# A change to a kernel

A Trainium2 kernel in raw Bass. Each change is traced through the code before it is run; then its result is given, and at the end why.

## The inputs

From the reference program:

~~~python
D_MODEL = 1024
BATCH = 1
SEQ = 512
DEPTH = 2
DEC_BATCH = 8
DEC_SEQ = 1
PAST_LEN = 2048
PAGE_SIZE = 128
N_A = DEPTH // 2
N_B = DEPTH - N_A
RWKV_HEAD = 64
RWKV_H = D_MODEL // RWKV_HEAD
DECAY_LORA = 64
AAA_LORA = 64
N_MIX = 6
GN_EPS = 64e-5
MLA_H = 8
QK_NOPE = 128
QK_ROPE = 64
V_HEAD = 128
Q_LORA = 384
KV_LORA = 256
ROPE_THETA = 10000.0
ATTN_SCALE = (QK_NOPE + QK_ROPE) ** -0.5
Q_BLOCK = 128
EPS = 1e-6
kernel_name = "yoco_rwkv7_mla_step"
_drawn_inputs = setup_inputs
def setup_inputs(seed: int = 0) -> dict:
    key = jax.random.key(seed)
    ks = iter(jax.random.split(key, 64))
    def nrm(shape, scale=1.0):
        return jax.random.normal(next(ks), shape, jnp.float32) * scale
    D = D_MODEL
    n_pages = PAST_LEN // PAGE_SIZE
    n_used = DEC_BATCH * n_pages
    n_phys = n_used + n_used // 4
    page_table = jax.random.permutation(next(ks), n_phys)[:n_used].reshape(DEC_BATCH, n_pages).astype(jnp.int32)
    H, K = RWKV_H, RWKV_HEAD
    return {
        "x_prompt": nrm((BATCH, SEQ, D)),
        "x_sample": nrm((DEC_BATCH, DEC_SEQ, D)),
        "c_prompt": nrm((BATCH, D)),
        "c_sample": nrm((DEC_BATCH, D)),
        "state_wkv": nrm((N_A, DEC_BATCH, H, K, K), 0.3),
        "state_shift": nrm((N_A, DEC_BATCH, D)),
        "cache_kv_latent": nrm((n_phys, PAGE_SIZE, KV_LORA)),
        "cache_k_rope": nrm((n_phys, PAGE_SIZE, QK_ROPE)),
        "page_table": page_table,
        "ada_w": nrm((DEPTH, D, 3 * D), 0.5 * D ** -0.5),
        "ada_b": nrm((DEPTH, 3 * D), 0.02),
        "norm_pre": 1.0 + nrm((DEPTH, D), 0.02),
        "norm_post": 1.0 + nrm((DEPTH, D), 0.02),
        "a_mu": jax.random.uniform(next(ks), (N_A, N_MIX, D), jnp.float32),
        "a_w_in": nrm((N_A, 4, D, D), D ** -0.5),
        "a_w0": -2.0 + nrm((N_A, D), 0.5),
        "a_w1": nrm((N_A, D, DECAY_LORA), D ** -0.5),
        "a_w2": nrm((N_A, DECAY_LORA, D), 0.5 * DECAY_LORA ** -0.5),
        "a_a0": nrm((N_A, D), 0.3),
        "a_a1": nrm((N_A, D, AAA_LORA), D ** -0.5),
        "a_a2": nrm((N_A, AAA_LORA, D), 0.5 * AAA_LORA ** -0.5),
        "a_k_k": 0.85 + nrm((N_A, D), 0.02),
        "a_k_a": 1.0 + nrm((N_A, D), 0.02),
        "a_r_k": nrm((N_A, H, K), 0.1),
        "a_gn_w": 1.0 + nrm((N_A, D), 0.02),
        "a_gn_b": nrm((N_A, D), 0.02),
        "a_w_out": nrm((N_A, D, D), D ** -0.5),
        "kv_ada_w": nrm((D, 2 * D), 0.5 * D ** -0.5),
        "kv_ada_b": nrm((2 * D,), 0.02),
        "kv_norm": 1.0 + nrm((D,), 0.02),
        "kv_w_a": nrm((D, KV_LORA + QK_ROPE), D ** -0.5),
        "kv_a_norm": 1.0 + nrm((KV_LORA,), 0.02),
        "kv_w_b": nrm((KV_LORA, MLA_H, QK_NOPE + V_HEAD), KV_LORA ** -0.5),
        "b_w_in": nrm((N_B, D, Q_LORA + MLA_H * V_HEAD), D ** -0.5),
        "b_q_norm": 1.0 + nrm((N_B, Q_LORA), 0.02),
        "b_w_q": nrm((N_B, Q_LORA, MLA_H, QK_NOPE + QK_ROPE), Q_LORA ** -0.5),
        "b_w_out": nrm((N_B, MLA_H * V_HEAD, D), (MLA_H * V_HEAD) ** -0.5),
    }
def setup_inputs(seed=0):
    import zlib
    import numpy as np
    out = dict(_drawn_inputs(seed))
    spreads = {}
    factors = {'norm_post': 4.63, 'a_gn_w': 6.062, 'a_gn_b': 6.429, 'kv_norm': 3.155, 'b_q_norm': 6.515}
    for name, (base, spread) in spreads.items():
        noise = np.random.default_rng([zlib.crc32(name.encode()), seed]).standard_normal(out[name].shape)
        drawn = base * np.exp(spread * noise) if base else spread * noise
        out[name] = __import__('jax').numpy.asarray(drawn.astype(out[name].dtype))
    for name, factor in factors.items():
        out[name] = (out[name] * factor).astype(out[name].dtype)
    return out
~~~

## The kernel

This version passes the check below. Parts that the changes do not touch are left out, as marked.

~~~python
from contextlib import ExitStack
import numpy as np
import concourse.bass as bass
from concourse import mybir
F32 = mybir.dt.float32
I32 = mybir.dt.int32
ALU = mybir.AluOpType
ACT = mybir.ActivationFunctionType
AX_X = mybir.AxisListType.X
P = 128
D = 1024
KT = D // P
T = 512
NS = 8
N = T + NS
HALF = N // 2
HD = 64
PAIRS = D // P
C = 64
# ... lines 20 to 26 stand in the diff
EPS = 1e-6
H = 8
NOPE = 128
ROPE = 64
# ... lines 31 to 52 left out
ARENA = 10060
G32 = 32
def build(nc, d, o):
    ctx = ExitStack()
    with ctx:
        def sb(name, shape, dt=F32):
            return ctx.enter_context(nc.sbuf_tensor(name, shape, dt))
        def sem(name):
            return ctx.enter_context(nc.semaphore(name))
# ... lines 62 to 83 left out
        cutA = cutter(arena, ARENA)
        cutX = cutter(ring[:, 2, :], 4096)
        cut0 = cutter(R0[:, :, :].rearrange("p a b -> p (a b)"), KT * N)
# ... lines 87 to 95 stand in the diff
        lora2 = cutA(2 * P).rearrange("p (s e) -> p s e", s=2)
        stat = arena[:, ARENA - N:ARENA]
        Sout = cutA(P)
        AR = [cutA(2 * T).rearrange("p (a c t) -> p a c t", a=2, c=NCH) for _ in range(2)]
        Vt = cutA(T).rearrange("p (t x) -> p t x", t=TT)
        pc = cutA(2 * NCH).rearrange("p (s c) -> p s c", s=2)
        Sall = cutA((NCH - 1) * C).rearrange("p (c i) -> p c i", c=NCH - 1)
        HY = cutA(2 * T)
        Hs, Zt = (HY[:, T * i:T * i + T].rearrange("p (b t) -> p b t", b=BLK) for i in range(2))
# ... lines 105 to 111 stand in the diff
        sg, aT = wa[:, 0, :], wa[:, 1, :]
        cum, cumx = cut2(N), sg
# ... lines 114 to 116 left out
        gT = [cut2(N) for _ in range(2)]
        bon = [cut2(N) for _ in range(2)]
        BKt = cutA(2 * T)
        Bt, Kt_ = BKt[:, 0:T], BKt[:, T:2 * T]
        AX = BKt.rearrange("p (b x) -> p b x", b=BLK)
        WU = cutA(2 * T)
# ... lines 123 to 128 stand in the diff
        def inputs_of(cp):
            return HY.rearrange("p (q c x) -> p q c x", q=2 * TT, c=2)[:, :, cp, :]
# ... lines 131 to 133 left out
        pj = ctx.enter_context(nc.psum_tensor("pj", [P, 2, 2, 512], F32))
        bk = ctx.enter_context(nc.psum_tensor("bk", [P, 4, 512], F32))
# ... lines 136 to 141 left out
        Y = XM[:, 3, :, :]
# ... lines 143 to 146 left out
        SQ = R2[:, :, :]
# ... lines 148 to 214 left out
        s_mask = sem("masks_loaded")
# ... lines 216 to 219 left out
        s_bz = sem("ada_banks_cleared")
# ... lines 221 to 223 left out
        s_adr, s_adt = sem("ada_rows_stored"), sem("ada_rows_turned")
# ... lines 225 to 237 left out
        s_dve, s_act, s_pool = sem("dve_steps"), sem("act_steps"), sem("pool_steps")
# ... lines 239 to 245 left out
        s_M = sem("chunk_products_done")
        s_Me = sem("chunk_products_masked")
        s_Z = sem("inverse_z_product")
# ... lines 249 to 254 stand in the diff
        s_WU = sem("inverse_times_operands")
        s_WUa = sem("inverse_products_by_act")
# ... lines 257 to 376 left out
            def mark(ins, s=None):
                s = own if s is None else s
                count[id(s)] = count.get(id(s), 0) + 1
                ins.then_inc(s, 1)
                return s, count[id(s)]
            def then(ins, s=None):
                eng.wait_ge(*mark(ins, s))
# ... lines 384 to 389 left out
        def _(sp):
            for name, dst in (("cT", cT[:, :, :]), ("ident", ident[:, :]), ("ones", ones[:, :]),
                              ("vecs", vecs[:, :, :]), ("adab", adab[:, :]),
                              ("sel", sel[:, :])):
                sp.dma_start(dst, d[name]).then_inc(s_const, 16)
# ... lines 395 to 431 left out
            for name, dst in (("cosT", cosT), ("sinT", sinT), ("cosN", cosN), ("sinN", sinN), ("kvg", kvg),
                              ("qng", qng), ("causal", causal)):
                sp.dma_start(dst, d[name]).then_inc(s_cb, 16)
# ... lines 435 to 453 left out
        def _(act):
            then, mark = counter(act, s_act)
# ... lines 456 to 462 stand in the diff
            act.dma_start(ptab[:, :], d["page_table"]).then_inc(s_pt, 16)
            act.dma_start(prow[:, :], d["prow"]).then_inc(s_pt, 16)
            def first_ada_rows(g):
# ... lines 466 to 468 left out
                mark(A(arow[g % 2], bk[:, g % 2, :], ACT.Identity), s_adr)
# ... lines 470 to 479 left out
            for k in range(KT // 2, KT):
                last = A(R1[:, k, 0:T], R1[:, k, 0:T], ACT.Identity, scale=A0[:, k, 0:1], bias=mod[:, M_SH0 + k, 0:1])
# ... lines 482 to 490 left out
            def prep(m, part):
# ... lines 492 to 527 left out
                if part == "cum":
                    act.wait_ge(s_pd, 5 * m + 1)
                    mark(A(ecum, cum, ACT.Exp, scale=-E05))
                    mark(A(einv, cum, ACT.Exp, scale=E05))
                    mark(A(cumx, cumx, ACT.Exp, scale=-E05), s_pa)
                if part == "tv":
                    act.wait_ge(s_pjm, NUSE * m + U_TV + 1)
                    mark(A(Vt.rearrange("p t x -> p (t x)"), pj[:, 0, 0, :], ACT.Identity), s_ra)
                if part == "tb":
# ... lines 537 to 539 left out
                    for a, q in ((0, Q_B), (1, Q_K)):
                        last = A(MM[:, :, q, :].rearrange("p (h t) x -> p t h x", h=2),
                                 pj[:, 1, a, :].rearrange("p (t h x) -> p t h x", t=TT, h=2), ACT.Identity)
# ... lines 543 to 545 left out
            def operands(m):
                act.wait_ge(s_AT, m + 1)
                act.wait_ge(s_M, 5 * m + 5)
                mark(A(AX.rearrange("p (h t) x -> p t h x", h=2)[:, :, :, 0:C],
# ... lines 550 to 555 stand in the diff
                act.wait_ge(s_HY, m + 1)
                mark(A(inputs_of(0), bk[:, 0, :].rearrange("p (q x) -> p q x", q=2 * TT), ACT.Identity), s_HYa)
            def ada_rows_between(m):
                act.wait_ge(s_ada_mm, ADA_FIRST + m + 1)
                mark(A(adarow, bk[:, 1, :], ACT.Identity), s_adr)
            def state_out(m):
# ... lines 562 to 564 left out
                mark(A(Sout[0:HD], bk[0:HD, 3, 0:P], ACT.Identity), s_Soa)
            def squares(m):
                act.wait_ge(s_gnd, m + 1)
                mark(A(ysq, yc, ACT.Square), s_gna)
# ... lines 569 to 572 left out
            for part in ("r", "k", "wa", "kk", "cum", "g", "v", "tv", "tb"):
                prep(0, part)
            for m in range(PAIRS):
                more = m + 1 < PAIRS
                operands(m)
# ... lines 578 to 583 stand in the diff
                    prep(m + 1, "g")
                ada_rows_between(m)
                if more:
                    prep(m + 1, "v")
                state_out(m)
                if more:
                    prep(m + 1, "tv")
                squares(m)
                deviations(m)
                if more:
                    prep(m + 1, "tb")
# ... lines 595 to 597 left out
            def ada_rows(i):
                act.wait_ge(s_wu, i + 1)
                mark(A(laterow, late_rows(i), ACT.Identity), s_lr)
            def ada_tiles(i):
                act.wait_ge(s_lt, i + 1)
                for t in range(ADA_MT):
                    n = ADA_MT * (LATE + i) + t
                    mark(A(mod[:, n, :], bk[:, 1, 9 * t:9 * t + 9], ACT.Identity, bias=adab[:, n:n + 1]), s_adb)
            act.wait_ge(s_dt, 1)
            mark(A(dturn[0:HD, 0:4, :], pj[0:HD, 0, 0, :].rearrange("p (q j) -> p q j", q=4), ACT.Identity))
            then(A(dturn[0:HD, 4:6, :], pj[0:HD, 0, 1, 0:256].rearrange("p (q j) -> p q j", q=2), ACT.Identity), s_dta)
            for hp in range(2):
                act.dma_start(dq[hp * HD:(hp + 1) * HD], dturn[0:HD, :, hp * HD:(hp + 1) * HD]).then_inc(s_dq, 16)
            def out_tile(layer, t):
                act.wait_ge(s_om, KT * layer + t + 1)
                if t < SPL:
                    ps, sq, y = pj[:, t % 2, 0, :], SQ[:, t, 0:T], Y[:, t, 0:T]
                else:
                    ps, sq, y = pjs[t % 2], two(SQ[:, t, :]), two(Y[:, t, :])
# ... lines 617 to 757 left out
        def _(pe):
# ... lines 759 to 774 left out
            for g in range(ADA_FIRST):
# ... lines 776 to 779 left out
                if g < 2:
                    pe.wait_ge(s_bz, 2)
# ... lines 782 to 801 left out
            def project(m, e, k0=0, k1=KT):
                s = e % 2
                if k0 == 0:
                    if m == 0:
                        if e == 3:
                            pe.wait_ge(s_xmp, 1)
                        else:
                            pe.wait_ge(s_xm, (4, 5, 3)[e])
                    if e == 0:
                        pe.wait_ge(s_pw[m % 2], 32 * (m // 2 + 1))
                        if m >= 2:
                            pe.wait_ge(s_ada_out, ADA_FIRST + m - 1)
                        if m >= 1:
                            pe.wait_ge(s_ra, 7 * m - 1)
                        else:
                            pe.wait_ge(s_hida, 2)
                    if e == 1 and m >= 1:
                        pe.wait_ge(s_ra, 7 * m)
                    if e == 2:
                        pe.wait_ge(s_rd, 3 * m + 1)
                    if e == 3:
                        pe.wait_ge(s_ra, 7 * m + 4)
                w = ring[:, m % 2, :].rearrange("p (e k c) -> p e k c", e=4, k=KT)
                for k in range(k0, k1):
                    for a in range(2):
                        last = mm(pj[:, s, a, 0:HALF], w[:, e, k, :], XM[:, e, k, a * HALF:(a + 1) * HALF],
                                  start=(k == 0), stop=(k == KT - 1))
                if k1 == KT:
                    last.then_inc(s_pjm, 1)
# ... lines 831 to 841 left out
            def head_sums(m, which):
# ... lines 843 to 848 left out
                for a in range(2):
                    for h in range(2):
                        r = slice(h * HD, (h + 1) * HD)
# ... lines 852 to 858 left out
            def turn_bk(m):
                pe.wait_ge(s_pd, 5 * m + 5)
                pe.wait_ge(s_rd, 3 * m + 3)
                for a, x in ((0, cum), (1, sqk)):
# ... lines 863 to 865 left out
            def chunk_products(m, half):
                v = m % 2
                b = 0 if half else 2
                if half == 1:
                    pe.wait_ge(s_pd, 5 * m + 3)
                    if m >= 1:
                        pe.wait_ge(s_HYa, m)
                        pe.wait_ge(s_adr, ADA_FIRST + m)
# ... lines 874 to 890 stand in the diff
                    last = tr(bk[:, 2, t * P:(t + 1) * P], AR[m % 2][:, 0, 2 * t:2 * t + 2, :].rearrange("p c t -> p (c t)"),
                              ident[:, :])
                last.then_inc(s_AT, 1)
# ... lines 894 to 905 stand in the diff
                for b in range(BLK):
                    h, t = b // TT, b % TT
                    for cp in range(2):
                        r = slice(cp * C, (cp + 1) * C)
                        last = mm(bk[r, 3, b * C:(b + 1) * C], MM[r, b, Q_AK, :], Vt[r, t, h * HD:(h + 1) * HD],
                                  start=True, stop=True)
# ... lines 912 to 931 stand in the diff
                    pe.wait_ge(s_HYd, m + 1)
                last = ada_half(bk[:, 1, :], ring[:, m % 2, :].rearrange("p (k e) -> p k e", k=KT), i)
                if i == 1:
                    last.then_inc(s_ada_mm, 1)
            def ada_turn(m):
                pe.wait_ge(s_adr, ADA_FIRST + m + 1)
                pe.wait_ge(s_ra, 7 * (m + 1) + 5 if m + 1 < PAIRS else 7 * (m + 1))
# ... lines 939 to 945 stand in the diff
                            r = slice(cp * C, (cp + 1) * C)
                            last = mm(bk[r, h, t * P:(t + 1) * P], Tt[r, h * TT + t, :], AX[r, h * TT + t, :],
                                      start=True, stop=True)
                    last.then_inc(s_WU, 1)
            def transition_products(m):
# ... lines 951 to 953 left out
                for t in range(TT):
                    for cp in range(2):
                        for h in range(2):
                            r, b = slice(cp * C, (cp + 1) * C), h * TT + t
                            last = mm(bk[h * HD:(h + 1) * HD, 2 + cp, t * P:(t + 1) * P], WUn[r, b, 0:C],
                                      MM[r, b, Q_RB:Q_B + 1, :].rearrange("p q x -> p (q x)"), start=True, stop=True)
                last.then_inc(s_RG, 1)
            def chunk_inputs(m):
                for n in range(2):
                    for t in range(TT):
                        for i in range(2):
                            for cp in range(2):
                                for h in range(2):
                                    r, b = slice(cp * C, (cp + 1) * C), h * TT + t
                                    vals = WUn[r, b, C:P] if i == 0 else Vt[r, t, h * HD:(h + 1) * HD]
                                    keys = MM[r, b, ((Q_B, Q_K), (Q_RB, Q_RK))[n][i], :]
                                    lhsT, rhs_ = (keys, vals) if n == 0 else (vals, keys)
                                    c0 = 256 * n + t * C
                                    last = mm(bk[h * HD:(h + 1) * HD, cp, c0:c0 + C], lhsT, rhs_,
# ... lines 973 to 976 left out
            def scan(m, ch):
# ... lines 978 to 981 left out
                else:
                    pe.wait_ge(s_Se, (NCH - 1) * m + ch - 1)
                c0 = ch % TT * P + C
# ... lines 985 to 988 left out
            def outputs(m, ch):
                for h in range(2):
                    r = slice(h * HD, (h + 1) * HD)
                    last = mm(bk[r, 2, ch * C:(ch + 1) * C], state(ch)[r], AR[m % 2][r, 1, ch, :], start=True, stop=True)
                if ch == NCH - 1:
                    last.then_inc(s_Y, 1)
            def norm_sums(m, n):
# ... lines 996 to 999 left out
                x = ysq if n else yc
                for h in range(2):
                    r = slice(h * HD, (h + 1) * HD)
                    last = mm(bk[r, 2, :], ones[r, 0:HD], x[r, :], start=True, stop=True)
                last.then_inc(s_gnp, 1)
            def turn_state(m):
                pe.wait_ge(s_Se, (NCH - 1) * (m + 1))
                tr(bk[0:HD, 3, 0:P], state(NCH), ident[:, :]).then_inc(s_So, 1)
            def arrived(n):
                pe.wait_ge(s_w[n % 3], 16 * (n // 3 + 1))
            def late_ada(i, i0, i1):
# ... lines 1011 to 1015 left out
                w = ring[:, n % 3, :].rearrange("p (k e) -> p k e", k=KT)
                for half in range(i0, i1):
# ... lines 1018 to 1024 stand in the diff
            head_sums(0, 0)
            project(0, 3)
            project(0, 2)
# ... lines 1028 to 1031 left out
            project(1, 0, 0, 4)
            for m in range(PAIRS):
                more = m + 1 < PAIRS
                chunk_products(m, 0)
                if more:
                    project(m + 1, 0, 4, 6)
# ... lines 1038 to 1040 left out
                if more:
                    project(m + 1, 0, 6, KT)
                for l in range(NLEV):
                    level_z(m, l)
                    if more:
                        if l == 0:
                            project(m + 1, 1, 0, KT // 2)
                        if l == 1:
                            project(m + 1, 1, KT // 2, KT)
                        if l == 2:
                            lora(m + 1)
# ... lines 1052 to 1062 stand in the diff
                if more:
                    project(m + 1, 2, 1, 2)
                transition_products(m)
                chunk_inputs(m)
                if more:
                    project(m + 1, 2, 2, 3)
                for ch in range(1, NCH):
                    scan(m, ch)
                    if ch >= 3:
                        outputs(m, ch - 2)
                    if ch <= 2:
                        ada_part(m, ch - 1)
                    elif more:
                        project(m + 1, 2, ch, ch + 1)
                outputs(m, NCH - 2)
                outputs(m, NCH - 1)
                if more:
# ... lines 1080 to 1083 left out
                if more:
                    turn_v(m + 1)
                norm_sums(m, 0)
                if m + 2 < PAIRS:
                    project(m + 2, 0, 0, 2)
# ... lines 1089 to 1268 left out
            for a in range(2):
                for h in range(H):
                    c0 = (a * H + h) * NS
# ... lines 1272 to 1294 left out
            def turn_cache(n):
# ... lines 1296 to 1305 left out
                for k in range(2):
                    c0 = (4 * g + 2 * k) * ROPE
# ... lines 1308 to 1401 left out
        def _(pool):
# ... lines 1403 to 1415 left out
            for m in range(PAIRS):
# ... lines 1417 to 1431 left out
                    if q < 7:
                        mark(last)
# ... lines 1434 to 1440 stand in the diff
                                     pc[:, v, :].unsqueeze(2).to_broadcast([P, NCH, C]), ALU.mult), s_Dg)
            bi = lambda q: dq[:, q, :].unsqueeze(1).to_broadcast([P, HD, HD])
            bj = lambda x: x.unsqueeze(2).to_broadcast([P, HD, HD])
# ... lines 1444 to 1477 left out
        def _(dve):
            then, mark = counter(dve, s_dve)
# ... lines 1480 to 1486 stand in the diff
                                     bk[:, 2 + g % 2, 0:36].rearrange("p (t n) -> p t n", n=9),
                                     adab[:, ADA_MT * g:ADA_MT * (g + 1)].unsqueeze(2).to_broadcast([P, ADA_MT, 9]),
# ... lines 1489 to 1494 left out
            then(V.tensor_tensor(R1[:, :, :], R0[:, :, :], stat.unsqueeze(1).to_broadcast([P, KT, N]), ALU.mult))
# ... lines 1496 to 1499 left out
            then(V.tensor_tensor(A0[:, :, :], A0[:, :, :],
                                 vecs[:, V_PRE0, :].unsqueeze(2).to_broadcast([P, KT, 9]), ALU.mult), s_a0)
# ... lines 1502 to 1507 left out
            mark(V.tensor_tensor(R2[:, :, 1:T], R1[:, :, 0:T - 1], R1[:, :, 1:T], ALU.subtract))
            mark(V.tensor_scalar(R2[:, :, 0:1], R1[:, :, 0:1], -1.0, None, ALU.mult))
            dve.wait_ge(s_l1, 32)
            then(V.tensor_tensor(R2[:, :, T:N], shin, R1[:, :, T:N], ALU.subtract), s_r2)
            then(V.tensor_copy(shout, R1[:, :, T - 1:N]), s_shout)
            for n, (e, dst) in enumerate(((4, 0), (5, 1), (2, 2), (0, 0), (1, 1))):
                if n >= 3:
                    dve.wait_ge(s_hid, n - 2)
                for k in range(KT):
                    last = V.scalar_tensor_tensor(XM[:, dst, k, :], R2[:, k, :], vecs[:, V_MU + e, k:k + 1],
# ... lines 1518 to 1523 left out
            def chunk(x):
                return x[:, 0:T].rearrange("p (c t) -> p c t", c=NCH)
            def prep(m, part):
                v = m % 2
                col = lambda n: vecs[:, n, m:m + 1]
                if part == "g":
                    dve.wait_ge(s_pa, 4 * m + 4)
                    if m >= 1:
                        dve.wait_ge(s_pp, 3 * m)
                        dve.wait_ge(s_pjm, NUSE * m)
# ... lines 1534 to 1540 stand in the diff
                    dve.wait_ge(s_pjm, NUSE * m + U_SS + 1)
                    then(V.tensor_scalar(two(sqk), pjs[0], 1e-24, None, ALU.max), s_rd)
                if part == "kk":
                    dve.wait_ge(s_pa, 4 * m + 2)
                    then(V.scalar_tensor_tensor(kkT, kT, col(V_KK), sqk, ALU.mult, ALU.mult), s_pd)
                if part == "rk":
                    dve.wait_ge(s_pp, 3 * m + 1)
                    then(V.scalar_tensor_tensor(tmb, rT, col(V_RK), kmT, ALU.mult, ALU.mult), s_pd)
                if part == "bon":
                    dve.wait_ge(s_pjm, NUSE * m + U_BO + 1)
                    dve.wait_ge(s_ra, 7 * m + 5)
                    then(V.tensor_tensor(two(bon[v]), pjs[1], two(vT), ALU.mult), s_rd)
                if part == "ar":
                    dve.wait_ge(s_pa, 4 * m + 3)
                    then(V.tensor_tensor(AR[v][:, 0, :, :], chunk(kkT), chunk(cumx), ALU.mult))
                    then(V.tensor_tensor(AR[v][:, 1, :, :], chunk(rT), chunk(ecum), ALU.mult))
                    then(V.tensor_copy(pc[:, v, :], ecum[:, C - 1:T:C]))
                if part == "bt":
                    dve.wait_ge(s_pp, 3 * m + 2)
                    then(V.tensor_tensor(Bt, bT[:, 0:T], einv[:, 0:T], ALU.mult))
                    then(V.tensor_tensor(Kt_, kmT[:, 0:T], einv[:, 0:T], ALU.mult), s_pd)
                if part == "bh":
                    pcb = pc[:, v, :].unsqueeze(2).to_broadcast([P, NCH, C])
                    then(V.tensor_tensor(chunk(cum), chunk(Bt), pcb, ALU.mult))
                    then(V.tensor_tensor(chunk(sqk), chunk(Kt_), pcb, ALU.mult), s_pd)
            def masks(m, half):
                if m == 0:
                    dve.wait_ge(s_store, 16)
                for h in range(2):
                    n = (0 if half else 2) + h
                    dve.wait_ge(s_M, 5 * m + 2 * (1 - half) + h + 1)
                    b0 = h * TT + 2 * half
                    then(V.tensor_tensor(MM[:, b0:b0 + 2, :, :].rearrange("p b (a q) t -> p b a (q t)", a=2)[:, :, :, 0:P],
                                         bk[:, n, :].rearrange("p (b a x) -> p b a x", b=2, a=2),
                                         maskM.rearrange("p (a x) -> p a x", a=2).unsqueeze(1).to_broadcast([P, 2, 2, P]),
                                         ALU.mult), s_Me)
            def level_one(m):
                dve.wait_ge(s_M, 5 * m + 5)
# ... lines 1579 to 1600 stand in the diff
            def tiles_of(cp, i):
                return bk[:, 2 + cp, :].rearrange("p (t x) -> p t x", t=TT)[:, :, i * C:(i + 1) * C]
            def transition(m):
                dve.wait_ge(s_Dg, m + 1)
                dve.wait_ge(s_RG, m + 1)
                for cp in range(2):
                    g, r = by_tile(GT)[:, :, cp, :], by_tile(AR[m % 2][:, 1, :, :])[:, :, cp, :]
                    mark(V.tensor_tensor(g, tiles_of(cp, 1), g, ALU.add))
                    last = V.tensor_tensor(r, tiles_of(cp, 0), r, ALU.add)
                    if cp == 0:
# ... lines 1611 to 1614 left out
            def scan(m, ch):
                dve.wait_ge(s_sc, (NCH - 1) * m + ch)
                if ch == 1:
                    dve.wait_ge(s_HYa, m + 1)
                    dve.wait_ge(s_HYd, m + 1)
                c0 = ch % TT * P + C
                then(V.tensor_tensor(Sall[:, ch - 1, :], bk[:, 3, c0:c0 + C], Hs[:, ch, :], ALU.add), s_Se)
            def ada_between(j):
                g = ADA_FIRST + j
                dve.wait_ge(s_adt, ADA_FIRST + j + 1)
                mark(V.tensor_tensor(mod[:, ADA_MT * g:ADA_MT * (g + 1), :],
                                     pj[:, 0, 1, 0:36].rearrange("p (t n) -> p t n", n=9),
                                     adab[:, ADA_MT * g:ADA_MT * (g + 1)].unsqueeze(2).to_broadcast([P, ADA_MT, 9]),
                                     ALU.add), s_ada_out)
            def add_outputs(m):
                dve.wait_ge(s_Y, m + 1)
                then(V.tensor_tensor(yc[:, C:T], bk[:, 2, C:T], yc[:, C:T], ALU.add), s_yc)
            def center(m):
                dve.wait_ge(s_gnp, 2 * m + 1)
                then(V.scalar_tensor_tensor(yc, bk[:, 2, :], -1.0 / HD, yc, ALU.mult, ALU.add), s_gnd)
            def finish(m):
                v = m % 2
                dve.wait_ge(s_gna, 2 * m + 2)
                then(V.tensor_tensor(yc, yc, ysq, ALU.mult))
                then(V.tensor_scalar(yc, yc, vecs[:, V_GNW, m:m + 1], vecs[:, V_GNB, m:m + 1], ALU.mult, ALU.add))
                then(V.tensor_tensor(yc, yc, bon[v][:, 0:T], ALU.add))
                then(V.tensor_tensor(R1[:, m, 0:T], yc, gT[v][:, 0:T], ALU.mult), s_yT)
            for part in ("cum", "ss", "kk", "ar", "bt", "g", "rk"):
                prep(0, part)
            masks(0, 1)
            prep(0, "bon")
            prep(0, "bh")
            for m in range(PAIRS):
                more = m + 1 < PAIRS
# ... lines 1649 to 1651 left out
                    finish(m - 1)
                for l in range(NLEV):
# ... lines 1654 to 1662 stand in the diff
                    scan(m, ch)
                    if more and ch in (1, 3, 4, 6, 7):
                        prep(m + 1, (None, "kk", None, "g", "ar", None, "bt", "rk")[ch])
                add_outputs(m)
                ada_between(m)
                if more:
                    masks(m + 1, 1)
                center(m)
                if more:
                    prep(m + 1, "bon")
                    prep(m + 1, "bh")
            finish(PAIRS - 1)
            bi = lambda q: dq[:, q, :].unsqueeze(1).to_broadcast([P, HD, HD])
            bj = lambda x: x.unsqueeze(2).to_broadcast([P, HD, HD])
# ... lines 1677 to 1683 left out
            then(V.tensor_tensor(Wd1, Sd, wr.unsqueeze(1).to_broadcast([P, HD, HD]), ALU.mult), s_dd)
# ... lines 1685 to 1856 left out
def host_layout(i):
# ... lines 1858 to 1898 left out
    r["w_q"] = np.stack([cols(wq[:, :, 0:NOPE].reshape(QL, H * NOPE), H * NOPE).reshape(P, QT * D),
                         cols(np.concatenate([pe.reshape(QL, -1), pe[:, :, swap].reshape(QL, -1)], 1), D).reshape(P, QT * D)])
    kvb = i["kv_w_b"]
    uk = kvb[:, :, 0:NOPE]
    r["uk"] = np.concatenate([uk.reshape(2, P, H * NOPE).transpose(1, 0, 2).reshape(P, -1),
# ... lines 1904 to 1910 left out
    inv = f(ROPE_THETA) ** (-np.arange(ROPE // 2, dtype=f) / f(ROPE // 2))
    pos = np.concatenate([np.arange(T), np.full(NS, PAST)]).astype(f)
    ang = pos[:, None] * inv[None, :]
    cs = np.concatenate([np.cos(ang), np.cos(ang)], 1).astype(f)
    sn = np.concatenate([-np.sin(ang), np.sin(ang)], 1).astype(f)
    r["cosT"], r["sinT"] = (np.concatenate([a.T, a.T], 0).copy() for a in (cs, sn))
    r["cosN"], r["sinN"] = (np.ascontiguousarray(np.concatenate([a, np.zeros((5 * P - N, ROPE), f)], 0)
                            .reshape(5, P, ROPE).transpose(1, 0, 2)) for a in (cs, sn))
    r["causal"] = np.where(np.arange(P)[None, :] <= np.arange(P)[:, None], 0, NEG).astype(f)
    r["prow"] = (np.arange(P) % 8).astype(f)[:, None]
    r["sel"] = (np.arange(P)[:, None] % G32 == np.arange(9)[None, :]).astype(f)
    r["dmask"] = np.concatenate([np.kron(np.eye(NS), np.ones((1, H))), np.zeros((P - NS, NS * H))], 0).astype(f)
# ... lines 1923 to 1933 stand in the diff
OUTS = {"shift": (P, KT, 1 + NS), "wkv_p": (2 * PAIRS, HD, HD), "wkv_s": (P, HD, HD), "ckv": (N, KVL),
        "kpe": (N, ROPE), "y": (P, KT, N)}
# ... lines 1936 to 1951 left out
~~~

## The check

Each version is built for the chip and then run in the instruction-level simulator with its race detector on. The run must end, and the outputs must be finite and agree with the reference within bounds. A version can fail by a data race, a semaphore race, a deadlock, NaN or inf, wrong values, a read of memory that it has not written, or a refusal by the build. The simulator fills memory that was never written with NaN and refuses most reads of bytes that still belong to an earlier tile.

## Change 1, to the kernel above

~~~diff
--- before.py
+++ after.py
@@ -20,7 +20,8 @@
 NCH = T // C
 TT = T // P
 BLK = 2 * TT
-LEVELS = (2, 4, 8, 16, 32)
+LEVELS = (2, 4, 8, 16)
+QC = 32
 NLEV = len(LEVELS)
 LORA = 64
 GN_EPS = 64e-5
@@ -87,9 +88,9 @@
         cut2 = cutter(R2[:, :, :].rearrange("p a b -> p (a b)"), KT * N)
         maskM = cutA(256)
         lowm = cutA(C)
-        lv1 = cutA(2 * C).rearrange("p (a t) -> p a t", a=2)
-        lvm = cutA(NLEV * C).rearrange("p (l t) -> p l t", l=NLEV)
-        id64 = cutA(C)
+        lv1 = cutA(2 * QC).rearrange("p (a t) -> p a t", a=2)
+        lvm = cutA(NLEV * QC).rearrange("p (l t) -> p l t", l=NLEV)
+        id64, idq = cutA(C), cutA(QC)
         scanm = cutA(N)
         omka, nw0, na0 = cutA(KT), cutA(KT), cutA(KT)
         lhid = cutA(N)
@@ -105,7 +106,8 @@
         GT, Tt = (cutA(BLK * C).rearrange("p (b t) -> p b t", b=BLK) for _ in range(2))
         MM = cutX(BLK * 384).rearrange("p (b q t) -> p b q t", b=BLK, q=6)
         Q_AB, Q_RB, Q_B, Q_AK, Q_RK, Q_K = range(6)
-        Mab, Tm = (cutX(BLK * C).rearrange("p (b t) -> p b t", b=BLK) for _ in range(2))
+        Mab = cutX(BLK * C).rearrange("p (b t) -> p b t", b=BLK)
+        Tq, Tm = (cutX(BLK * QC).rearrange("p (b t) -> p b t", b=BLK) for _ in range(2))
         adarow = Mab.rearrange("p b t -> p (b t)")
         rT, kT, vT, bT, kmT = (cut0(N) for _ in range(5))
         wa = cut0(2 * N).rearrange("p (a n) -> p a n", a=2)
@@ -123,6 +125,7 @@
         WUn = WU.rearrange("p (b x) -> p b x", b=BLK)
         arow = [ring[:, 2, 2048 + 512 * i:2560 + 512 * i] for i in range(2)]
         yc = Zt.rearrange("p b t -> p (b t)")
+        Zq = yc[:, 0:BLK * QC].rearrange("p (b t) -> p b t", b=BLK)
         ysq = WU[:, 0:T]
         def by_tile(x):
             return x.rearrange("p (t c) x -> p t c x", t=TT)
@@ -249,6 +252,7 @@
         s_Ze = sem("inverse_z_stored")
         s_T = sem("inverse_t_product")
         s_Te = sem("inverse_t_stored")
+        s_Tc = sem("inverse_corner_placed")
         s_AT = sem("a_turned")
         s_X = sem("value_products_done")
         s_AX = sem("a_and_values_stored")
@@ -456,7 +460,7 @@
             A = nc.scalar.activation
             nc.scalar.preload_act_table_set("natural_log_exp_and_others")
             for name, dst in (("scanm", scanm), ("maskM", maskM), ("lowm", lowm), ("lv1", lv1), ("lvm", lvm),
-                              ("id64", id64)):
+                              ("id64", id64), ("idq", idq)):
                 act.dma_start(dst, d[name]).then_inc(s_mask, 16)
             act.dma_start(lora1, d["lora1"]).then_inc(s_l1, 16)
             act.dma_start(shin, d["shiftT"]).then_inc(s_l1, 16)
@@ -550,6 +554,14 @@
                        bk[:, 2, :].rearrange("p (t h x) -> p t h x", t=TT, h=2), ACT.Identity), s_AX)
                 act.wait_ge(s_X, m + 1)
                 mark(A(AX[:, :, C:P], bk[:, 3, :].rearrange("p (b x) -> p b x", b=BLK), ACT.Identity), s_AX)
+            def corner(m):
+                act.wait_ge(s_Te, (NLEV + 2) * m + NLEV + 1)
+                for cp in range(2):
+                    lo = slice(cp * C, cp * C + QC)
+                    last = A(Tt[lo, :, 0:QC], Tq[lo], ACT.Identity)
+                    if cp == 0:
+                        mark(last)
+                mark(last, s_Tc)
             def chunk_inputs(m):
                 act.wait_ge(s_WU, 2 * m + 1)
                 mark(A(WU[:, 0:T], bk[:, 0, :], ACT.Copy, scale=-1.0), s_WUa)
@@ -578,6 +590,7 @@
                 if more:
                     for part in ("r", "k", "wa", "kk"):
                         prep(m + 1, part)
+                corner(m)
                 chunk_inputs(m)
                 if more:
                     prep(m + 1, "cum")
@@ -874,17 +887,23 @@
                 elif m >= 1:
                     pe.wait_ge(s_gna, 2 * m)
                     pe.wait_ge(s_Soa, m)
-                for i in range(2):
-                    for a, x in ((0, Bt), (1, Kt_)):
-                        for cp in range(2):
-                            ch = 2 * (2 * half + i) + cp
-                            for h in range(2):
-                                r = slice(h * HD, (h + 1) * HD)
-                                c0 = i * 256 + a * P
-                                last = mm(bk[cp * C:(cp + 1) * C, b + h, c0:c0 + P], x[r, ch * C:(ch + 1) * C],
-                                          AR[v][r, :, ch, :], start=True, stop=True)
-                                if i == 1 and a == 1 and cp == 1:
-                                    last.then_inc(s_M, 1)
+                halves = [(i, cp, h) for i in range(2) for cp in range(2) for h in range(2)]
+                for i, cp, h in halves:
+                    r, ch = slice(h * HD, (h + 1) * HD), 2 * (2 * half + i) + cp
+                    for q in range(2):
+                        p0 = cp * C + q * QC
+                        mm(bk[p0:p0 + QC, b + h, i * 256:i * 256 + QC], Bt[r, ch * C + q * QC:ch * C + (q + 1) * QC],
+                           AR[v][r, 0, ch, q * QC:(q + 1) * QC], start=True, stop=True)
+                for i, cp, h in halves:
+                    r, ch = slice(h * HD, (h + 1) * HD), 2 * (2 * half + i) + cp
+                    mm(bk[cp * C:(cp + 1) * C, b + h, i * 256 + C:i * 256 + P], Bt[r, ch * C:(ch + 1) * C],
+                       AR[v][r, 1, ch, :], start=True, stop=True)
+                for i, cp, h in halves:
+                    r, ch = slice(h * HD, (h + 1) * HD), 2 * (2 * half + i) + cp
+                    last = mm(bk[cp * C:(cp + 1) * C, b + h, i * 256 + P:i * 256 + 2 * P], Kt_[r, ch * C:(ch + 1) * C],
+                              AR[v][r, :, ch, :], start=True, stop=True)
+                    if i == 1 and cp == 1:
+                        last.then_inc(s_M, 1)
             def turn_a(m):
                 pe.wait_ge(s_Me, 5 * m + 4)
                 for t in range(TT):
@@ -894,12 +913,14 @@
             def plain_products(m):
                 v = m % 2
                 pe.wait_ge(s_Me, 5 * m + 4)
-                for h in range(2):
-                    r = slice(h * HD, (h + 1) * HD)
-                    for ch in range(NCH):
-                        t, cp = ch // 2, ch % 2
-                        last = mm(bk[cp * C:(cp + 1) * C, h, t * C:(t + 1) * C], AR[v][r, 0, ch, :],
-                                  Bt[r, ch * C:(ch + 1) * C], start=True, stop=True)
+                for ch in range(NCH):
+                    t, cp = ch // 2, ch % 2
+                    for q in range(2):
+                        for h in range(2):
+                            r, p0 = slice(h * HD, (h + 1) * HD), cp * C + q * QC
+                            last = mm(bk[p0:p0 + QC, h, t * C + (1 - q) * QC:(t + 1) * C],
+                                      AR[v][r, 0, ch, q * QC:(q + 1) * QC], Bt[r, ch * C:ch * C + (q + 1) * QC],
+                                      start=True, stop=True)
                 last.then_inc(s_M, 1)
             def value_products(m):
                 pe.wait_ge(s_ra, 7 * m + 6)
@@ -912,20 +933,34 @@
                 last.then_inc(s_X, 1)
             def blocks(out, lhsT, rhs_):
                 for b in range(BLK):
-                    for cp in range(2):
-                        r = slice(cp * C, (cp + 1) * C)
-                        last = mm(bk[r, out, b * C:(b + 1) * C], lhsT[r, b, :], rhs_[r, b, :], start=True, stop=True)
+                    for q in range(4):
+                        r = slice(q * QC, (q + 1) * QC)
+                        last = mm(bk[r, out, b * QC:(b + 1) * QC], lhsT[r, b, :], rhs_[r, b, :], start=True, stop=True)
                 return last
             def level_z(m, l):
-                pe.wait_ge(s_Te, (NLEV + 1) * m + l + 1)
-                blocks(0, Mab, Tt).then_inc(s_Z, 1)
+                pe.wait_ge(s_Te, (NLEV + 2) * m + l + 1)
+                blocks(0, Mab[:, :, QC:C], Tq).then_inc(s_Z, 1)
             def level_t(m, l):
                 if l == 0:
                     pe.wait_ge(s_AX, 2 * m + 1)
-                pe.wait_ge(s_Ze, NLEV * m + l + 1)
-                blocks(2, Tm, Zt).then_inc(s_T, 1)
-                if l < NLEV - 1:
-                    blocks(1, Zt, Tm).then_inc(s_T, 1)
+                pe.wait_ge(s_Ze, (NLEV + 1) * m + l + 1)
+                blocks(2, Tm, Zq).then_inc(s_T, 1)
+                blocks(1, Zq, Tm).then_inc(s_T, 1)
+            def corner_z(m):
+                pe.wait_ge(s_Te, (NLEV + 2) * m + NLEV + 1)
+                for b in range(BLK):
+                    for cp in range(2):
+                        r, lo = slice(cp * C + QC, (cp + 1) * C), slice(cp * C, cp * C + QC)
+                        last = mm(bk[lo, 0, b * QC:(b + 1) * QC], Mab[r, b, 0:QC], Tq[r, b, :], start=True, stop=True)
+                last.then_inc(s_Z, 1)
+            def corner_t(m):
+                pe.wait_ge(s_Ze, (NLEV + 1) * (m + 1))
+                for b in range(BLK):
+                    for cp in range(2):
+                        r, lo = slice(cp * C + QC, (cp + 1) * C), slice(cp * C, cp * C + QC)
+                        mm(bk[lo, 2, b * QC:(b + 1) * QC], Tm[lo, b, :], Zq[lo, b, :], start=True, stop=True)
+                        last = mm(bk[r, 2, b * QC:(b + 1) * QC], id64[r, QC:C], Tq[r, b, :], start=True, stop=True)
+                last.then_inc(s_T, 1)
             def ada_part(m, i):
                 if i == 0:
                     pe.wait_ge(s_adl[m % 2], 16 * (m // 2 + 1))
@@ -939,7 +974,8 @@
                 ada_columns(pj[:, 0, 1, :], adarow).then_inc(s_adt, 1)
             def inverse_products(m):
                 pe.wait_ge(s_AX, 2 * m + 2)
-                pe.wait_ge(s_Te, (NLEV + 1) * (m + 1))
+                pe.wait_ge(s_Te, (NLEV + 2) * (m + 1))
+                pe.wait_ge(s_Tc, m + 1)
                 for h in range(2):
                     for t in range(TT):
                         for cp in range(2):
@@ -1018,7 +1054,7 @@
                     last = ada_half(late_rows(i), w, half)
                 if i1 == 2:
                     last.then_inc(s_wu, 1)
-            pe.wait_ge(s_mask, 96)
+            pe.wait_ge(s_mask, 112)
             project(0, 0)
             project(0, 1)
             lora(0)
@@ -1052,11 +1088,13 @@
                         if l == 3:
                             head_sums(m + 1, 0)
                             project(m + 1, 3, 0, KT // 2)
-                        if l == 4:
-                            project(m + 1, 3, KT // 2, KT)
                     elif l in (1, 2):
                         late_ada(0, l - 1, l)
                     level_t(m, l)
+                corner_z(m)
+                if more:
+                    project(m + 1, 3, KT // 2, KT)
+                corner_t(m)
                 if more:
                     project(m + 1, 2, 0, 1)
                 inverse_products(m)
@@ -1434,7 +1472,7 @@
                 then(last, s_pp)
                 pool.wait_ge(s_pd, 5 * m + 3)
                 if m == 0:
-                    pool.wait_ge(s_mask, 96)
+                    pool.wait_ge(s_mask, 112)
                 else:
                     pool.wait_ge(s_sc, (NCH - 1) * m)
                 then(G.tensor_tensor(GT, id64.unsqueeze(1).to_broadcast([P, NCH, C]),
@@ -1480,7 +1518,8 @@
             V = nc.vector
             dve.wait_ge(s_const, 96)
             then(V.memset(pj[:, :, :, HALF:512], 0.0), s_bz)
-            then(V.memset(bk[:, 0:2, :], 0.0), s_bz)
+            then(V.memset(bk[:, 0:4, :], 0.0), s_bz)
+            then(V.memset(Tt, 0.0))
             def ada(g):
                 dve.wait_ge(s_adt, g + 1)
                 mark(V.tensor_tensor(mod[:, ADA_MT * g:ADA_MT * (g + 1), :],
@@ -1534,7 +1573,7 @@
                     then(V.tensor_tensor(two(gT[v]), pjs[1], two(gT[v]), ALU.mult), s_rd)
                 if part == "cum":
                     dve.wait_ge(s_pa, 4 * m + 1)
-                    dve.wait_ge(s_mask, 96)
+                    dve.wait_ge(s_mask, 112)
                     then(V.tensor_tensor_scan(cum, scanm, sg, 0.0, ALU.mult, ALU.add))
                     then(V.tensor_tensor(cumx, cum, sg, ALU.subtract), s_pd)
                 if part == "ss":
@@ -1579,22 +1618,28 @@
                 then(V.tensor_tensor(Mab.rearrange("p (h b) t -> p h b t", h=2),
                                      bk[:, 0:2, 0:256].rearrange("p h (b t) -> p h b t", b=TT),
                                      lowm.unsqueeze(1).unsqueeze(1).to_broadcast([P, 2, TT, C]), ALU.mult), s_Me)
-                idb = id64.unsqueeze(1).to_broadcast([P, BLK, C])
-                for x, dst, a in ((MM[:, :, Q_AB, :], Tt, 1), (Mab, Tm, 0)):
-                    then(V.scalar_tensor_tensor(dst, x, -1.0, lv1[:, a, :].unsqueeze(1).to_broadcast([P, BLK, C]),
+                idb = idq.unsqueeze(1).to_broadcast([P, BLK, QC])
+                for x, dst, a in ((MM[:, :, Q_AB, 0:QC], Tq, 1), (Mab[:, :, QC:C], Tm, 0)):
+                    then(V.scalar_tensor_tensor(dst, x, -1.0, lv1[:, a, :].unsqueeze(1).to_broadcast([P, BLK, QC]),
                                                 ALU.mult, ALU.mult))
                     then(V.tensor_tensor(dst, dst, idb, ALU.add), s_Te if a else None)
+            def quarters(n):
+                return bk[:, n, 0:BLK * QC].rearrange("p (b t) -> p b t", b=BLK)
             def level_z(m, l):
-                dve.wait_ge(s_Z, NLEV * m + l + 1)
-                then(V.tensor_tensor(Zt, bk[:, 0, :].rearrange("p (b t) -> p b t", b=BLK),
-                                     lvm[:, l, :].unsqueeze(1).to_broadcast([P, BLK, C]), ALU.mult), s_Ze)
+                dve.wait_ge(s_Z, (NLEV + 1) * m + l + 1)
+                then(V.tensor_tensor(Zq, quarters(0), lvm[:, l, :].unsqueeze(1).to_broadcast([P, BLK, QC]), ALU.mult), s_Ze)
             def level_t(m, l):
-                n = (2 * NLEV - 1) * m + 2 * l
+                n = (2 * NLEV + 1) * m + 2 * l
                 dve.wait_ge(s_T, n + 1)
-                mark(V.tensor_tensor(Tt, Tt, bk[:, 2, :].rearrange("p (b t) -> p b t", b=BLK), ALU.subtract), s_Te)
-                if l < NLEV - 1:
-                    dve.wait_ge(s_T, n + 2)
-                    mark(V.tensor_tensor(Tm, Tm, bk[:, 1, :].rearrange("p (b t) -> p b t", b=BLK), ALU.subtract))
+                mark(V.tensor_tensor(Tq, Tq, quarters(2), ALU.subtract), s_Te)
+                dve.wait_ge(s_T, n + 2)
+                mark(V.tensor_tensor(Tm, Tm, quarters(1), ALU.subtract))
+            def corner(m):
+                dve.wait_ge(s_Z, (NLEV + 1) * (m + 1))
+                then(V.tensor_scalar(Zq, quarters(0), -1.0, None, ALU.mult), s_Ze)
+            def corner_out(m):
+                dve.wait_ge(s_T, (2 * NLEV + 1) * (m + 1))
+                mark(V.tensor_copy(Tt[:, :, QC:C], quarters(2)), s_Te)
             def inverse_products(m):
                 dve.wait_ge(s_WU, 2 * m + 2)
                 then(V.tensor_scalar(WU[:, T:2 * T], bk[:, 1, :], -1.0, None, ALU.mult), s_WUd)
@@ -1654,9 +1699,11 @@
                     level_z(m, l)
                     if more and l == 3:
                         prep(m + 1, "ss")
-                    if more and l == 4:
-                        prep(m + 1, "cum")
                     level_t(m, l)
+                corner(m)
+                if more:
+                    prep(m + 1, "cum")
+                corner_out(m)
                 inverse_products(m)
                 transition(m)
                 for ch in range(1, NCH):
@@ -1923,11 +1970,13 @@
     r["ident"] = np.eye(P, dtype=f)
     r["ones"] = np.ones((P, P), f)
     s, t = np.meshgrid(np.arange(P) % C, np.arange(C), indexing="ij")
-    r["maskM"] = np.concatenate([t > s, t >= s, t > s, t >= s], 1).astype(f)
-    r["lowm"] = (t < s).astype(f)
+    r["maskM"] = np.concatenate([(t > s % QC) & (t < QC), t >= s, t > s, t >= s], 1).astype(f)
+    r["lowm"] = np.where(t < QC, s >= QC, t - QC < s % QC).astype(f)
     off = lambda a, b, m: (a // (2 * m) == b // (2 * m)) & (a % (2 * m) >= m) & (b % (2 * m) < m)
-    r["lv1"] = np.stack([off(s, t, 1), off(t, s, 1)], 1).astype(f)
-    r["lvm"] = np.stack([off(t, s, m) for m in LEVELS], 1).astype(f)
+    sq, tq = np.meshgrid(np.arange(P) % QC, np.arange(QC), indexing="ij")
+    r["lv1"] = np.stack([off(sq, tq, 1), off(tq, sq, 1)], 1).astype(f)
+    r["lvm"] = np.stack([off(tq, sq, m) for m in LEVELS], 1).astype(f)
+    r["idq"] = (sq == tq).astype(f)
     r["id64"] = (s == t).astype(f)
     r["scanm"] = np.broadcast_to(np.where(np.arange(N) < T, np.arange(N) % C != 0, False).astype(f), (P, N)).copy()
     return r
~~~

### Trace

1. Hunks in order.
 - LEVELS loses 32, so NLEV=4; QC=32.
 - lv1, lvm shrink; idq is new in the arena.
 - cutX: Mab stays, Tq and Tm are BLK*32.
 - Zq is a view of yc. Semaphore s_Tc is new.
 - ACT loads idq; ACT gets `corner(m)`, placed before chunk_inputs.
 - chunk_products and plain_products write 32-row pieces in banks b+h and h.
 - blocks, level_z, level_t use 32x32 tiles; corner_z, corner_t are new (banks 0, 2).
 - inverse_products waits are renumbered; s_mask 96 becomes 112 in PE, Pool and DVE.
 - DVE clears banks 0:4 and Tt; level_one, level_z, level_t, corner, corner_out change.
 - Host masks and idq.

2. Space. BLK=8. cutX: 3072 + 512 + 256 + 256 = 4096, exactly the ring slot. Arena: lv1 128 to 64, lvm 320 to 128, idq +32, so 224 columns fewer. Both fit.

3. Mask load. The loop has scanm, maskM, lowm, lv1, lvm, id64, idq: 7 x 16 = 112, matching all three printed waits. Host lv1 is (128,2,32), lvm (128,4,32), idq (128,32), equal to the tiles.

4. chunk_products. For q the rows p0..p0+31 get columns i*256..+32, from Bt quarter q against AR quarter q. maskM's first part is `(t > s % QC) & (t < QC)`: strict upper diagonal block. Is anything read that no matmul wrote? Columns i*256+32..63 are read by `masks` and multiplied by 0; NaN there would survive. `V.memset(bk[:, 0:4, :], 0.0)` wrote all four banks, and later contents are finite products. The first PE group waits `s_bz, 2`, which counts the pj memset and the bk memset, so no later ada write to banks 2 or 3 meets the clear. Closed. Whether lines 759-774 issue PE work earlier is not printed.

5. s_M. The increment fires at i=1, cp=1 for h=0 and h=1: two per half, four, plus one from plain_products, five. `masks` waits 5m+2(1-half)+h+1: unchanged. Bank b+h receives only row tile h, so in these products two row tiles never share a bank. The h=0 increment comes after every matmul of bank b, because matmuls complete in program order (TensorE page).

6. plain_products. q=0: columns t*64+32..63, rhs 32 columns; q=1: columns t*64..+63, rhs 64 columns. Shapes agree. So Mab[:, QC:C] holds the diagonal blocks and Mab[32..63, 0:QC] the corner M21. lowm is `s >= QC` left and `t - QC < s % QC` right. The unwritten upper-left piece meets a 0 over finite data. Closed.

7. Levels. Tq starts from MM AB columns 0:32 with lv1[1] (upper), Tm from Mab[:, QC:C] with lv1[0]. Levels 2, 4, 8, 16 build a 32x32 inverse. blocks puts K rows 32q into output rows 32q, so each row tile has its own quadrant of the bank. Starts 0, 32, 64, 96 are the tile positions the Trainium skill lists for TensorE; the body of `mm` is left out.

8. s_Te per m: level_one 1, level_t 4, corner_out 1 = 6 = NLEV+2. level_z waits 6m+l+1: at m=0 1..4; at m=3 19..22; at m=7 43..46. s_Z and s_Ze: 4+1 = 5. s_T: 8+1 = 9; DVE uses 9m+2l+1 and +2, last m=7, l=3: 70 and 71, corner_out 72. The removed `l < NLEV - 1` condition is gone on both engines. Counts agree.

9. Does corner_t read a finished Tm? DVE issues the last Tm update, then corner, whose completion is s_Ze 5(m+1); PE waits for that. ScalarE and VectorE queues are strict FIFO, and the Vector page warns only about a same-engine consumer with no wait. The DVE op after the Tm update, corner, reads bank 0 and writes Zq, not Tm. The following level's update of Tm has `then(Zq)` between. Closed.

10. Corner algebra. The wanted Tt corner is -T11^T M21^T T22^T. corner_z: lhsT = Mab[r, b, 0:QC], rhs = Tq[r], output rows lo: M21^T T22^T. DVE negates into Zq. corner_t: Tm[lo]^T Zq[lo] = T11^T times that: correct sign. The second matmul, id64[r, QC:C] (rows 32..63, columns 32..63, the identity) times Tq[r], places T22^T on rows r. So quarters(2) is the whole right half of Tt. DVE corner also reads rows r of bank 0, last written by level_z(3): finite, and Zq[r] is unused.

11. Left half of Tt. ACT copies Tq[lo] to Tt[lo, :, 0:QC]; lo = 0..31 and 64..95. Rows r of the left half come from the memset and no later printed line writes them. The memset is ordered before ACT by s_Te. Could other data live there at the start? By the printed cuts Tt starts at 6616 and ends at 7128, while stat starts at 9540. The placements of lora1 and shin are left out.

12. WAR on Tt and Tq. ACT corner(m) waits s_Te 6m+5; DVE reached it after `s_WU, 2m`, so PE reads of Tt for m-1 are over. DVE overwrites Tq at level_one(m+1) after `s_WU, 2m+2`, which PE issues only after `s_Tc, m+1`. The cp=0 copy precedes the cp=1 copy in ACT's FIFO, the same form as ecum before s_pa. Closed.

13. PSUM reuse. corner_z writes bank 0 after s_Te, hence after level_z(3) read it. corner_t writes bank 2 after s_Ze from corner, issued after level_t(3) read bank 2. inverse_products writes banks 0 and 1 after s_Te 6(m+1), hence after quarters(0), quarters(1) and quarters(2) were read. corner_t's lo and r row tiles land in different quadrants. No collision.

14. Cycle? ACT corner(m) follows prep kk(m+1), which needs DVE `ss`, placed before level_t(3), and PE head_sums, issued before level_t(3). DVE `cum` needs s_pa 4(m+1)+1, from ACT prep before corner. PE project(m+1,3) second half has no wait (k0 is not 0). PE inverse_products waits s_Tc; ACT reaches it without anything from inverse_products(m). ACT prep cum follows chunk_inputs and needs DVE cum, issued before corner_out. For m=7 the preps vanish and the chain is shorter. No cycle.

15. Aliases. adarow = Mab: ACT writes it after s_ada_mm, which PE raises after corner_z(m) in order. Zq lies in yc, whose last reader, finish(m-1), precedes the levels on DVE with its ops waited. Apart from the `Q_AB` read in level_one and Zq, MM, WU and HY uses are unchanged.

16. Weighing. Algebra, counts, masks and orders all close. The riskiest new access is the right-half and left-half assembly of Tt by two engines, closed by `pe.wait_ge(s_Tc, m + 1)` with `s_Te, (NLEV + 2) * (m + 1)`. What remains is unprinted: `mm` with 32-row operands at partition 96, and early tenants of Tt's bytes. The forecast is a pass.

Verdict before the run: it passes the check (chance of passing: 77 in 100).

### Result

The version passed the check. It also gave the right result on a Trainium2 chip.

## Why change 1 passed

A near version failed with a data race:

~~~text
PsumBankConflict: PSUM bank conflict (core 0): PE WRITE(bk) and the earlier DVE WRITE(bk) both use PSUM bank 6, partitions 0-31, and nothing orders them: the earlier instruction is DVE instruction #3 and engine PE is only synchronized with DVE instructions through #2.
Prior Instruction I-10786 : DVE Memset wait:S[ada_banks_cleared]>=2 out=[dt.float32@bk_set+1024:[[2048, 128], [1, 1024]]] mode=Const constant=0  update:S[dve_steps]++1
[cut]
~~~

From that version to this one:

~~~diff
--- before.py
+++ after.py
@@ -1519,6 +1519,5 @@
             dve.wait_ge(s_const, 96)
             then(V.memset(pj[:, :, :, HALF:512], 0.0), s_bz)
-            then(V.memset(bk[:, 0:2, :], 0.0), s_bz)
-            then(V.memset(bk[:, 2:4, :], 0.0))
+            then(V.memset(bk[:, 0:4, :], 0.0), s_bz)
             then(V.memset(Tt, 0.0))
             def ada(g):
~~~

The easiest place to break was the start-up clear. `chunk_products` now writes only the 32x32 diagonal pieces of the first block. `masks` still reads that block whole, multiplying the unwritten pieces by 0, which would not remove a NaN. In pair 0 these reads reach banks 2 and 3 of `bk` as well as 0 and 1, so all four must be cleared.

Those banks are also used early: `ada` reads `bk[:, 2 + g % 2, 0:36]`, so PE fills them during the first ada groups. PE's printed guard is `pe.wait_ge(s_bz, 2)`. The passing code has exactly two increments behind it: the `pj` memset and `V.memset(bk[:, 0:4, :], 0.0)`.

The near version cleared `bk[:, 2:4, :]` in a third memset whose `then` had no `s_bz`. The message shows that memset at `bk_set+1024`, updating `dve_steps`, and PE synchronized only through DVE instruction #2. The message's bank 6 is `bk` bank 2 by that offset. The PE write is likely the ada turn; the message does not name it.

The rule is in the message: PE and DVE writes to one PSUM bank and partitions need an order. The Trainium skill's PSUM page says such a collision is a hardware error. The near version on a chip: not run.

The new `Tt` is guarded by `s_Te` at `(NLEV + 2) * (m + 1)` and `s_Tc` at `m + 1`.

The trace in hindsight. The forecast was right. Step 4 decided it: it asked what `masks` reads that no matmul wrote, found the four-bank memset, and tied it to `s_bz, 2`. That is exactly the link the near version lacked. The final step ranked the assembly of `Tt` as riskier, but step 4 had already closed the real risk.

The recount agrees: 4096 columns in the ring slot, 224 fewer in the arena, `Tt` at 6616 to 7128, 6 increments of `s_Te`, 5 of `s_Z` and 9 of `s_T` per pair.

Steps 4, 7, 11 and 14 leaned partly on left-out lines: the early PE work, the body of `mm`, the early users of those bytes, and parts of the ACT preps. The simulator and chip results settle that 32-row operands at partition 96 work and that nothing spoils the zeros in `Tt`.

To carry over. To carry over: when a change leaves parts of a PSUM bank unwritten and relies on a start-up clear, check that every clear of a bank the PE writes early is covered by what the PE waits for (for example counted in the semaphore value, or issued by the same engine before a clear that is counted in it), not only by the clearing engine's own counter.
